# Reordering and pairwise interleaving of the seven up-projection products, with the matching schedule changes on the Scalar, Vector and GpSimd engines

A Trainium2 kernel in raw Bass, reviewed for correctness before it was run.

## The reference

~~~python
import math
import jax, jax.numpy as jnp
from jax import lax
import numpy as np
D_MODEL = 1024
BATCH = 1
SEQ = 512
DEPTH = 2
DEC_BATCH = 8
DEC_SEQ = 8
PAST_LEN = 4096
PAGE_SIZE = 128
CONV_WIDTH = 512
CONV_K = 3
RET_HEADS = 4
RET_DK = 128
RET_DV = 256
RET_QK_WIDTH = RET_HEADS * RET_DK
RET_V_WIDTH = RET_HEADS * RET_DV
RET_CHUNK = 128
MEM_LEN = 256
MEM_HEADS = 4
MEM_HEAD_DIM = 128
MEM_WIDTH = MEM_HEADS * MEM_HEAD_DIM
N_BRANCH = 3
D_FF = 4 * D_MODEL
ROPE_BASE = 10000.0
LN_EPS = 1e-5
GN_EPS = 1e-6
DEEPNORM_ALPHA = (2 * DEPTH) ** 0.25
DEEPNORM_BETA = (8 * DEPTH) ** -0.25
SPLITS = (CONV_WIDTH, CONV_WIDTH, CONV_WIDTH, RET_QK_WIDTH, RET_QK_WIDTH,
          RET_V_WIDTH, RET_V_WIDTH, MEM_WIDTH, N_BRANCH * D_MODEL)
IN_WIDTH = sum(SPLITS)
kernel_name = "hybrid_conv_retention_memory_deepnorm_step"
def layer_norm(x, g, b):
    xf = x.astype(jnp.float32)
    mu = xf.mean(-1, keepdims=True)
    var = jnp.square(xf - mu).mean(-1, keepdims=True)
    y = (xf - mu) * lax.rsqrt(var + LN_EPS) * g.astype(jnp.float32) + b.astype(jnp.float32)
    return y.astype(x.dtype)
def rotary(x, pos):
    half = x.shape[-1] // 2
    inv = ROPE_BASE ** (-jnp.arange(half, dtype=jnp.float32) / half)
    ang = pos.astype(jnp.float32)[:, None] * inv[None, :]
    cos = jnp.cos(ang)[None, :, None, :]
    sin = jnp.sin(ang)[None, :, None, :]
    xf = x.astype(jnp.float32)
    x1, x2 = xf[..., :half], xf[..., half:]
    return jnp.concatenate([x1 * cos - x2 * sin, x1 * sin + x2 * cos], axis=-1)
def short_conv(u, buf, w):
    t = u.shape[1]
    full = jnp.concatenate([buf.astype(u.dtype), u], axis=1)
    y = full[:, 0:t] * w[0]
    for j in range(1, CONV_K):
        y = y + full[:, j:j + t] * w[j]
    return y, full[:, -(CONV_K - 1):]
def retention(q, k, v, s0):
    b, t, h, _ = q.shape
    c = RET_CHUNK if t % RET_CHUNK == 0 else t
    n = t // c
    log_g = jnp.log1p(-jnp.exp2(-5.0 - jnp.arange(h, dtype=jnp.float32)))
    idx = jnp.arange(c, dtype=jnp.float32)
    rel = idx[:, None] - idx[None, :]
    causal = rel >= 0
    dmask = jnp.where(causal[None], jnp.exp(jnp.where(causal, rel, 0.0)[None] * log_g[:, None, None]), 0.0)
    q_decay = jnp.exp((idx + 1.0)[None, :] * log_g[:, None])
    k_decay = jnp.exp((c - 1.0 - idx)[None, :] * log_g[:, None])
    chunk_decay = jnp.exp(c * log_g)
    def to_chunks(a):
        return a.reshape(b, n, c, h, a.shape[-1]).transpose(1, 0, 3, 2, 4)
    def step(s, inp):
        qi, ki, vi = inp
        scores = jnp.einsum('bhid,bhjd->bhij', qi, ki) * dmask[None]
        o = (jnp.einsum('bhij,bhje->bhie', scores, vi)
             + jnp.einsum('bhid,bhde->bhie', qi, s) * q_decay[None, :, :, None])
        s = (s * chunk_decay[None, :, None, None]
             + jnp.einsum('bhjd,bhje->bhde', ki * k_decay[None, :, :, None], vi))
        return s, o
    s_final, o = lax.scan(step, s0, (to_chunks(q), to_chunks(k), to_chunks(v)))
    o = o.transpose(1, 0, 3, 2, 4).reshape(b, t, h, v.shape[-1])
    return o, s_final
def mem_kv(mem, w_mem_kv_l):
    b, m, _ = mem.shape
    kv = mem @ w_mem_kv_l
    k, v = jnp.split(kv, 2, axis=-1)
    return (k.reshape(b, m, MEM_HEADS, MEM_HEAD_DIM), v.reshape(b, m, MEM_HEADS, MEM_HEAD_DIM))
def mem_attention(q, mk, mv):
    s = jnp.einsum('bthd,bmhd->bhtm', q, mk).astype(jnp.float32) * (MEM_HEAD_DIM ** -0.5)
    p = jax.nn.softmax(s, axis=-1).astype(mv.dtype)
    return jnp.einsum('bhtm,bmhd->bthd', p, mv)
def trunk_layer(x, pos, conv_buf, ret_state, mk, mv, w_in, b_gate, conv_w, ret_gn_g,
                w_conv_out, w_ret_out, w_mem_out, w_out, ln1_g, ln1_b, w_up, w_down, ln2_g, ln2_b):
    b, t, _ = x.shape
    split_idx = np.cumsum(np.array(SPLITS))[:-1].tolist()
    proj = x @ w_in
    cb, cc, ch, rq, rk, rv, rg, mq, gl = jnp.split(proj, split_idx, axis=-1)
    conv_y, new_buf = short_conv(cc * ch, conv_buf, conv_w)
    a_out = (cb * conv_y) @ w_conv_out
    q = rotary(rq.reshape(b, t, RET_HEADS, RET_DK), pos)
    k = rotary(rk.reshape(b, t, RET_HEADS, RET_DK), pos) * (RET_DK ** -0.5)
    v = rv.reshape(b, t, RET_HEADS, RET_DV).astype(jnp.float32)
    o, new_state = retention(q, k, v, ret_state.astype(jnp.float32))
    mu = o.mean(-1, keepdims=True)
    var = jnp.square(o - mu).mean(-1, keepdims=True)
    o = ((o - mu) * lax.rsqrt(var + GN_EPS)).reshape(b, t, RET_V_WIDTH) * ret_gn_g.astype(jnp.float32)
    b_out = (jax.nn.silu(rg.astype(jnp.float32)) * o).astype(x.dtype) @ w_ret_out
    m_out = mem_attention(mq.reshape(b, t, MEM_HEADS, MEM_HEAD_DIM), mk, mv).reshape(b, t, MEM_WIDTH) @ w_mem_out
    g = jax.nn.sigmoid((gl + b_gate).astype(jnp.float32)).astype(x.dtype).reshape(b, t, N_BRANCH, D_MODEL)
    merged = g[:, :, 0] * a_out + g[:, :, 1] * b_out + g[:, :, 2] * m_out
    x = layer_norm(DEEPNORM_ALPHA * x + merged @ w_out, ln1_g, ln1_b)
    hdn = jnp.square(jax.nn.relu(x @ w_up))
    x = layer_norm(DEEPNORM_ALPHA * x + hdn @ w_down, ln2_g, ln2_b)
    return x, new_buf, new_state.astype(ret_state.dtype)
def setup_inputs(seed: int = 0) -> dict:
    key = jax.random.key(seed)
    ks = jax.random.split(key, 24)
    f32 = jnp.float32
    nrm = lambda k, shape, scale: jax.random.normal(k, shape, f32) * scale
    return {
        "x_prompt": nrm(ks[0], (BATCH, SEQ, D_MODEL), 1.0),
        "x_sample": nrm(ks[1], (DEC_BATCH, DEC_SEQ, D_MODEL), 1.0),
        "cache_mem_k": nrm(ks[2], (DEPTH, DEC_BATCH, MEM_LEN, MEM_HEADS, MEM_HEAD_DIM), 1.0),
        "cache_mem_v": nrm(ks[3], (DEPTH, DEC_BATCH, MEM_LEN, MEM_HEADS, MEM_HEAD_DIM), 1.0),
        "state_conv": nrm(ks[4], (DEPTH, DEC_BATCH, CONV_K - 1, CONV_WIDTH), 1.0),
        "state_ret": nrm(ks[5], (DEPTH, DEC_BATCH, RET_HEADS, RET_DK, RET_DV), RET_DK ** -0.5),
        "mem_prompt": nrm(ks[6], (BATCH, MEM_LEN, D_MODEL), 1.0),
        "w_in": nrm(ks[7], (DEPTH, D_MODEL, IN_WIDTH), D_MODEL ** -0.5),
        "b_gate": nrm(ks[8], (DEPTH, N_BRANCH * D_MODEL), 0.02),
        "conv_w": nrm(ks[9], (DEPTH, CONV_K, CONV_WIDTH), CONV_K ** -0.5),
        "ret_gn_g": 1.0 + nrm(ks[10], (DEPTH, RET_V_WIDTH), 0.02),
        "w_conv_out": nrm(ks[11], (DEPTH, CONV_WIDTH, D_MODEL), CONV_WIDTH ** -0.5),
        "w_ret_out": nrm(ks[12], (DEPTH, RET_V_WIDTH, D_MODEL), RET_V_WIDTH ** -0.5),
        "w_mem_out": nrm(ks[13], (DEPTH, MEM_WIDTH, D_MODEL), MEM_WIDTH ** -0.5),
        "w_out": nrm(ks[14], (DEPTH, D_MODEL, D_MODEL), DEEPNORM_BETA * D_MODEL ** -0.5),
        "w_mem_kv": nrm(ks[15], (DEPTH, D_MODEL, 2 * MEM_WIDTH), D_MODEL ** -0.5),
        "ln1_g": 1.0 + nrm(ks[16], (DEPTH, D_MODEL), 0.02),
        "ln1_b": nrm(ks[17], (DEPTH, D_MODEL), 0.02),
        "w_up": nrm(ks[18], (DEPTH, D_MODEL, D_FF), D_MODEL ** -0.5),
        "w_down": nrm(ks[19], (DEPTH, D_FF, D_MODEL), DEEPNORM_BETA * D_FF ** -0.5),
        "ln2_g": 1.0 + nrm(ks[20], (DEPTH, D_MODEL), 0.02),
        "ln2_b": nrm(ks[21], (DEPTH, D_MODEL), 0.02),
    }
def reference(x_prompt, x_sample, cache_mem_k, cache_mem_v, state_conv, state_ret, mem_prompt,
              w_in, b_gate, conv_w, ret_gn_g, w_conv_out, w_ret_out, w_mem_out, w_out, w_mem_kv,
              ln1_g, ln1_b, w_up, w_down, ln2_g, ln2_b):
    pos_p = jnp.arange(x_prompt.shape[1], dtype=jnp.int32)
    pos_s = PAST_LEN + jnp.arange(x_sample.shape[1], dtype=jnp.int32)
    bp = x_prompt.shape[0]
    xp, xs = x_prompt, x_sample
    mk_list, mv_list, cp_list, rp_list, cs_list, rs_list = [], [], [], [], [], []
    for l in range(DEPTH):
        lw = (w_in[l], b_gate[l], conv_w[l], ret_gn_g[l], w_conv_out[l], w_ret_out[l], w_mem_out[l],
              w_out[l], ln1_g[l], ln1_b[l], w_up[l], w_down[l], ln2_g[l], ln2_b[l])
        mk_p, mv_p = mem_kv(mem_prompt, w_mem_kv[l])
        conv0 = jnp.zeros((bp, CONV_K - 1, CONV_WIDTH), xp.dtype)
        ret0 = jnp.zeros((bp, RET_HEADS, RET_DK, RET_DV), state_ret.dtype)
        xp, cbuf_p, rst_p = trunk_layer(xp, pos_p, conv0, ret0, mk_p, mv_p, *lw)
        xs, cbuf_s, rst_s = trunk_layer(xs, pos_s, state_conv[l], state_ret[l],
                                        cache_mem_k[l], cache_mem_v[l], *lw)
        mk_list.append(mk_p)
        mv_list.append(mv_p)
        cp_list.append(cbuf_p)
        rp_list.append(rst_p)
        cs_list.append(cbuf_s)
        rs_list.append(rst_s)
    return (xp, xs, jnp.stack(mk_list), jnp.stack(mv_list), jnp.stack(cp_list),
            jnp.stack(rp_list), jnp.stack(cs_list), jnp.stack(rs_list))
_drawn_inputs = setup_inputs
def setup_inputs(seed=0):
    import zlib
    import numpy as np
    out = dict(_drawn_inputs(seed))
    spreads = {}
    factors = {'b_gate': 8.0, 'ret_gn_g': 8.0}
    for name, (base, spread) in spreads.items():
        noise = np.random.default_rng([zlib.crc32(name.encode()), seed]).standard_normal(out[name].shape)
        drawn = base * np.exp(spread * noise) if base else spread * noise
        out[name] = __import__('jax').numpy.asarray(drawn.astype(out[name].dtype))
    for name, factor in factors.items():
        out[name] = (out[name] * factor).astype(out[name].dtype)
    return out
~~~

## The kernel before

This version passed the check below.

Parts that the change does not touch are left out, as marked.

~~~python
import numpy as np
import concourse.bass as bass
from concourse import mybir
F32 = mybir.dt.float32
F32R = mybir.dt.float32r
ALU = mybir.AluOpType
ACT = mybir.ActivationFunctionType
AX = mybir.AxisListType
DEPTH = 2
D = 1024
SEQ, NB, TS = 512, 8, 8
NS = NB * TS
N = NS + SEQ
HALF = N // 2
P = 128
KT = D // P
CW, H, DK, DV, ML = 512, 4, 128, 256, 256
CHUNK = 128
NCH = SEQ // CHUNK
ALPHA = (2 * DEPTH) ** 0.25
LN_EPS, GN_EPS = 1e-5, 1e-6
ATT_SCALE = P ** -0.5
RET_SCALE = DK ** -0.5
LOG_G = [float(np.log1p(-np.exp2(-5.0 - h))) for h in range(H)]
G_CHUNK = [float(np.exp(CHUNK * g)) for g in LOG_G]
G_TS = [float(np.exp(TS * g)) for g in LOG_G]
PAD = NB * (TS + 2) + SEQ + 2
C_CB, C_CC, C_CH, C_RQ, C_MQ, C_GATE = 0, 512, 1024, 1536, 4608, 5120
T_RQK, T_RV, T_RG, T_RO, T_KV, T_MQ, T_CC, T_CH, T_CB = 0, 8, 16, 24, 40, 48, 52, 56, 60
T_AM, T_WO, T_FF, TILES = 64, 96, 104, 168
STATE_RING = 6
SEVEN = ((0, 0), (1, 0), (None, 1), (None, 2), (1, 1), (None, 3), (None, 4))
GRP = NB // 2
GT = GRP * TS
KV_RING = 5
SHIFT_TILES = 2
LAST_BY_POOL = (2, 3)
RING = 4
PIECE = KT * P
K_COS = 0
K_SIN = K_COS + N
K_DMP = K_SIN + N
K_DMS = K_DMP + H * P
K_QDP = K_DMS + H * NS
K_QDS = K_QDP + H * P
K_KDP = K_QDS + H * NS
K_KDS = K_KDP + H
K_ID = K_KDS + H * GRP
K_MEAN = K_ID + P
K_ALL = K_MEAN + P
V_BG, V_GN, V_CONV, V_LG1, V_LB1, V_LG2, V_LB2 = 0, 24, 32, 44, 52, 60, 68
V_ALL = 76
SIDE = [[("v", 0)], [("v", 1)], [("v", 1)], [("v", 1)]]
# ... lines 54 to 74 left out
def layers(nc, xT, memT, kT_cache, v_cache, conv_state, ret_state, w_in, w_conv_out, w_ret_out,
# ... lines 76 to 105 left out
    S = place("S", [P, H, DV], F32, a_r + 8192)
# ... lines 107 to 187 left out
    gp = nc.alloc_psum_tensor("gp", [P, 4, 512], F32)
    qb = nc.alloc_psum_tensor("qb", [P, 4, 512], F32)
    def pair(par):
        return gp[:, 2 * par:2 * par + 2, 0:HALF]
    COLS = (slice(0, HALF), slice(HALF, N))
# ... lines 193 to 254 left out
    relu_in = sem("relu_in")
    s_made, s_high, s_split = sem("s_made"), sem("s_high"), sem("s_split")
    b12_in, t_made, t_high, t_split = sem("b12_in"), sem("t_made"), sem("t_high"), sem("t_split")
    raw_high, raw_split = sem("raw_high"), sem("raw_split")
    prod_done, part_in, quarter_made = sem("prod_done"), sem("part_in"), sem("quarter_made")
    act_made, act_high = sem("act_made"), sem("act_high")
    hid_ready = sem("hid_ready")
    km_out, st_out, tail_out, y_out = sem("km_out"), sem("st_out"), sem("tail_out"), sem("y_out")
    def filled(eng, l, bank, tag):
        eng.wait_ge(side_full[bank], use(l, bank, tag))
    def drained(eng, l, bank, tag):
        eng.wait_ge(side_free[bank], use(l, bank, tag) + 1)
    def tile_is_done(eng, l, t):
        eng.wait_ge(tile_done, l * TILES + t + 1 + RING)
    def pair_no(l, g, p):
        return (l * 3 + g - 1) * 4 + p
    def square_of(h, k):
        if h == 1 and k >= 6:
            return var[:, COLS[1]] if k == 6 else sq_more[:, :]
        return sq[:, k % 2, COLS[h]]
    def seven_slot(w, n):
        return w[:, n // 2, n % 2 * 4 * P:(n % 2 + 1) * 4 * P].rearrange("p (k c) -> p k c", k=4)
    def value_rows(w, s, k):
        return w[:, s, k * 4 * P:(k + 1) * 4 * P]
    def value_bank(j, t):
        if j == 0:
            return gp[:, t - 1, :] if t else qb[:, 0, :]
        return (gp[:, 3, :], qb[:, 2, :], qb[:, 3, :], qb[:, 1, :], gp[:, 2, :])[t]
    def quarter(p, k_half, column):
        return stage[:, p % 2, 4 * k_half:4 * k_half + 4, column * P:(column + 1) * P]
    def pair_landed(eng, l, g, p):
        t = T_FF + 16 * g + 2 * p
        eng.wait_ge(stage_full[p % 2], l * (TILES * 4) + (t - t % 4) * 4 + 16)
    def seven_free(eng, l, g, p, n):
        if p == 0:
            tile_is_done(eng, l, T_FF + 16 * g - 4 + n // 2)
        else:
            eng.wait_ge(prod_done, 7 * pair_no(l, g, p - 1) + n + 1)
    def t_sum(i):
        return qb[:, i, :].rearrange("p (k c) -> p k c", k=4)
    def relu_of(p):
        return (relu, relu_odd)[p % 2]
    block_cm = nc.Block()
    block = block_cm.__enter__()
    @block.sync
    def _(sp):
        def load(l, t, half, src, after=None):
            sp.wait_ge(split_done, l * TILES + (t + 2 if after is None else after))
            rows = src.shape[0] * src.shape[1] // P
            sp.dma_start(stage[:, half, 0:rows, :], src.rearrange("l (k p) c -> p (l k) c", p=P)).then_inc(stage_full[half], 16)
        def four(l, t, w, col, rows=slice(0, D), after=None):
            for i in range(2):
                load(l, t + 2 * i, i, w[bass.ds(l, 1), rows, bass.ds(col + i * 2 * P, 2 * P)], after)
        def value_loads(l, t, col):
            for s in range(RING):
                sp.wait_ge(split_done, l * TILES + t + (4 if t == T_RV else s + 1))
                for half in range(2):
                    src = w_in[bass.ds(l, 1), bass.ds(2 * s * P, 2 * P), bass.ds(col + half * 2 * P, 2 * P)]
                    sp.dma_start(stage[:, half, 2 * s:2 * s + 2, :],
                                 src.rearrange("l (k p) c -> p (l k) c", p=P)).then_inc(value_in[s], 16)
        def x_pair(h, p):
            rows = slice(2 * p * P, (2 * p + 2) * P)
            return dict(out=r[:, 2 * p:2 * p + 2, COLS[h]], in_=xT[rows, COLS[h]].rearrange("(k p) c -> p k c", p=P))
        for q in range(KT):
            rows = slice(q % 4 * 2 * P, (q % 4 + 1) * 2 * P)
            src = w_in[0:1, rows, C_RQ + q // 4 * 2 * P:C_RQ + (q // 4 + 1) * 2 * P]
            sp.dma_start(stage[:, q // 4, q % 4 * 2:q % 4 * 2 + 2, :],
                         src.rearrange("l (k p) c -> p (l k) c", p=P)).then_inc(first_in[q], 16)
# ... lines 323 to 358 left out
        sp.wait_ge(y_out, 32 * KT)
        sp.wait_ge(km_out, 32 * DEPTH)
        sp.wait_ge(st_out, 16 * DEPTH)
        sp.wait_ge(tail_out, 16 * DEPTH)
        for i in range(STATE_RING):
            sp.wait_ge(s_out_done[i], 16 * state_loads(i) * DEPTH)
    @block.gpsimd
    def _(pool):
        pool.sem_inc(split_done, RING)
        def split_four(l, first, rows=(KT, KT), high_made=False, behind=None):
            n = l * TILES + first
            for s in range(RING):
                if behind is None:
                    pool.wait_ge(tile_done, n + s + 1)
                else:
                    pool.wait_ge(prod_done, 7 * behind[1] + min(2 * s + 2, 7))
                    if s == 1:
                        for i in (1, 0):
                            hidden_low(l, behind[0], 2, i)
                if s % 2 == 0 and not high_made:
                    pool.wait_ge(stage_full[s // 2], l * (TILES * 4) + first * 4 + 16)
                pool.sem_inc(split_begun, 1)
                nk = rows[s // 2]
                raw = stage[:, s // 2, 0:nk, (s % 2) * P:(s % 2 + 1) * P]
                hi, lo = (w[:, s, 0:nk * P].rearrange("p (k c) -> p k c", k=nk) for w in (w_hi, w_lo))
                if not high_made:
                    nc.gpsimd.tensor_scalar(hi, raw, 1.0, 1.0, ALU.mult, ALU.mult).then_inc(hi_done, 1)
                pool.wait_ge(hi_done, n + s + 1)
                for k in range(0, nk, 2):
                    ins = nc.gpsimd.tensor_tensor(lo[:, k:k + 2, :], raw[:, k:k + 2, :],
                                                  hi[:, k:k + 2, :].bitcast(F32), ALU.subtract)
                ins.then_inc(split_done, 1)
        def split_rows(l, first):
            n = l * TILES + first
            for s in range(RING):
                pool.wait_ge(tile_done, n + s + 1)
                pool.wait_ge(value_in[s], l * 64 + (first - T_RV) * 8 + 32)
                for k in range(2):
                    hi, lo = (value_rows(w, s, k).rearrange("p (a c) -> p a c", a=2) for w in (w_hi, w_lo))
                    raw = stage[:, :, 2 * s + k, :]
                    ins = nc.gpsimd.tensor_scalar(hi, raw, 1.0, 1.0, ALU.mult, ALU.mult)
                ins.then_inc(hi_done, 1)
                pool.wait_ge(hi_done, n + s + 1)
                for k in range(2):
                    hi, lo = (value_rows(w, s, k).rearrange("p (a c) -> p a c", a=2) for w in (w_hi, w_lo))
                    raw = stage[:, :, 2 * s + k, :]
                    for half in range(2):
                        ins = nc.gpsimd.tensor_tensor(lo[:, half, :], raw[:, half, :], hi[:, half, :].bitcast(F32),
                                                      ALU.subtract)
                ins.then_inc(split_done, 1)
            for half in range(2):
                pool.sem_inc(stage_full[half], 16)
        def raw_low(l, g, p, i):
            n = (0, 1, 4)[i]
            q = pair_no(l, g, p)
            raw = quarter(p, *SEVEN[n])
            hi, lo = seven_slot(w_hi, n), seven_slot(w_lo, n)
            pool.wait_ge(raw_high, 3 * q + i + 1)
            for k in (0, 2):
                ins = nc.gpsimd.tensor_tensor(lo[:, k:k + 2, :], raw[:, k:k + 2, :], hi[:, k:k + 2, :].bitcast(F32),
                                              ALU.subtract)
            ins.then_inc(raw_split, 1)
        def hidden_low(l, g, p, i):
            pool.wait_ge(act_high, 2 * pair_no(l, g, p) + 2 - i)
            nc.gpsimd.tensor_tensor(b_lo[:, 2 * p + i, :], relu_of(p)[:, i, :], b_hi[:, 2 * p + i, :].bitcast(F32),
                                    ALU.subtract).then_inc(hid_ready, 1)
        def layer(l, last):
# ... lines 426 to 441 left out
            for g in range(1, 4):
                for p in range(4):
# ... lines 444 to 449 left out
                    raw_low(l, g, p, 2)
                    pool.wait_ge(raw_split, 3 * pair_no(l, g, p) + 3)
                    pool.wait_ge(t_made, 4 * pair_no(l, g, p) + 4)
                    pool.sem_inc(hi_done, 2)
                    pool.sem_inc(split_done, 2)
# ... lines 455 to 458 left out
        for q in range(KT):
            pool.wait_ge(first_hi, q + 1)
            for k in (q % 4 * 2, q % 4 * 2 + 1):
                hi, lo = (w[:, q // 4 * 2:q // 4 * 2 + 2, k * P:(k + 1) * P] for w in (w_hi, w_lo))
# ... lines 463 to 465 left out
            if q % 4 == 3:
                pool.wait_ge(first_split, q + 1)
                pool.sem_inc(stage_full[q // 4], 16)
                pool.sem_inc(hi_done, 2)
# ... lines 470 to 472 left out
        for h in range(2):
            pool.wait_ge(last_mean_in[h], 1)
            for k in range(LAST_BY_POOL[h], KT):
                nc.gpsimd.tensor_tensor(r[:, k, COLS[h]], r[:, k, COLS[h]], racc[:, COLS[h]],
                                        ALU.subtract).then_inc(last_centred[h], 1)
    @block.tensor
    def _(pe):
        mm = nc.tensor.matmul
        pe.sem_inc(tile_done, RING)
        def turns(ks, by_half):
            if by_half:
                return [(k, n, half) for half in range(2) for k in ks for n in range(3)]
            return [(k, n, half) for k in ks for n in range(3) for half in range(2)]
        def product(l, t, half_t, i, hi, lo, nk=KT, wait_k=None, within=None, by_half=False):
            pe.wait_ge(split_done, l * TILES + t + 1 + RING)
            pe.wait_ge(pair_free[i % 2], l * (TILES // 2) + half_t + 1)
            order, last = turns(range(nk), by_half), None
            for at, (k, n, half) in enumerate(order):
                if wait_k is not None and n == half == 0:
                    wait_k(k)
                w, x = ((w_hi, hi), (w_hi, lo), (w_lo, hi))[n]
# ... lines 494 to 498 left out
        def half_product(l, t, part):
# ... lines 500 to 507 left out
            if part == 1:
                last.then_inc(tile_done, 1)
        def half_rows(j, half, hi, lo, ks):
            for k in ks:
                for n, (w, x) in enumerate(((w_hi, hi), (w_hi, lo), (w_lo, hi))):
# ... lines 513 to 555 left out
        def x_count(l, t):
            return l * 16 + (8 if t >= T_FF else 0)
        def closing_four(l, t, x, hi, lo):
            for j in range(4):
                may_start_a(l, t, j)
                half_rows(j, 0, hi, lo, range(KT)).then_inc(half_done, 1)
            for j in range(4):
                pe.wait_ge(added_a, l * 8 + 4 * x + j + 1)
# ... lines 564 to 568 left out
        def tiles_of(buf, first=None):
            def get(k, half):
                if first is None:
                    return buf[:, k, half * HALF:(half + 1) * HALF]
                return buf[:, bass.ds(first + k, 1), half * HALF:(half + 1) * HALF].rearrange("p a b -> p (a b)")
            return get
        X = (tiles_of(x_hi), tiles_of(x_lo))
        B = (tiles_of(b_hi), tiles_of(b_lo))
        M = (tiles_of(m_hi), tiles_of(m_lo))
        def take(l, bank, tag):
            pe.wait_ge(side_free[bank], use(l, bank, tag))
        def f32(out, lhsT, rhs, start=True, stop=True, shared=False):
            return mm(out, lhsT, rhs, start=start, stop=stop, **({"skip_group_check": True} if shared else {}))
        def average(bank, rows, start=True, stop=True):
            last = f32(qb[:, bank, 0:HALF], per_d, rows, start=start, stop=stop)
            if stop:
# ... lines 585 to 621 left out
        for l in range(DEPTH):
# ... lines 623 to 831 left out
            Z = (tiles_of(b_hi, 0), tiles_of(b_lo, 0))
            Y = (tiles_of(b_hi, 4), tiles_of(b_lo, 4))
            def gate_of(n, within=None, by_half=False):
                t = T_AM + 4 * (n // 2) + n % 2
                product(l, t, t // 2, n % 2, *X, within=within, by_half=by_half)
            def out_of(n, by_half=False):
                t = T_AM + 4 * (n // 2) + 2 + n % 2
                product(l, t, t // 2, 2 + n % 2, *(Y if n >= KT else Z), nk=4, by_half=by_half)
# ... lines 840 to 943 left out
                gate_of(n + 1)
                out_of(n)
                out_of(n + 1)
            for i in range(4):
                product(l, T_WO + i, (T_WO + i) // 2, i, *M,
                        wait_k=(lambda k: pe.wait_ge(m_ready, l * 8 + k + 1)) if i == 0 else None,
                        within=(lambda: norm_shift(l, 0)) if i == SHIFT_TILES else None)
            closing_four(l, T_WO + 4, 0, *M)
            def seven_products(g, p):
                q, half_t = pair_no(l, g, p), (T_FF + 16 * g + 2 * p) // 2
                a, b, c = (0, 3)[p % 2], 2, 1
                def rows_of(k_half, half):
                    return [[x[:, 4 * k_half + k, COLS[half]] for k in range(4)] for x in (x_hi, x_lo)]
                def rows_sum(i):
                    return [[x[:, i, k, :] for k in range(4)] for x in (s_hi, s_lo)]
                def one(n, bank, rows, start):
                    hi, lo = rows
                    for k in range(4):
                        for m, (w, x) in enumerate(((w_hi, hi), (w_hi, lo), (w_lo, hi))):
                            last = mm(gp[:, bank, 0:HALF], seven_slot(w, n)[:, k, :], x[k], start=(start and k == m == 0),
                                      stop=(k == 3 and m == 2), **({} if start else {"skip_group_check": True}))
                    last.then_inc(prod_done, 1)
                pe.wait_ge(raw_split, 3 * q + 1)
                pe.wait_ge(pair_free[0], l * (TILES // 2) + half_t + 1)
                one(0, a, rows_of(0, 0), True)
                pe.wait_ge(raw_split, 3 * q + 2)
                pe.wait_ge(pair_free[1], l * (TILES // 2) + half_t + 1)
                one(1, b, rows_of(1, 0), True)
                if g == 1 and p == 0:
                    pe.wait_ge(s_split, l * 4 + 4)
                pe.wait_ge(t_split, 4 * q + 1)
                one(2, c, rows_sum(0), True)
                pe.wait_ge(t_split, 4 * q + 2)
                pe.wait_ge(part_in, 4 * q + 1)
                one(3, a, rows_sum(1), False)
                pe.wait_ge(raw_split, 3 * q + 3)
                pe.wait_ge(part_in, 4 * q + 2)
                one(4, c, rows_sum(3), False)
                pe.wait_ge(t_split, 4 * q + 3)
                pe.wait_ge(part_in, 4 * q + 3)
                one(5, a, rows_sum(2), False)
                pe.wait_ge(t_split, 4 * q + 4)
                pe.wait_ge(quarter_made, 4 * q + 1)
                one(6, b, rows_of(1, 1), True)
                pe.sem_inc(tile_done, 2)
            def mlp(g, first=False, last=False):
                if first:
                    four_a(l, T_FF, ks_between=lambda: norm_stats(l, 0, 1))
                    four_b(l, T_FF, relu_a)
                    for i in range(4, 8):
                        product(l, T_FF + i, (T_FF + i) // 2, i, *X)
                else:
                    for p in range(4):
                        seven_products(g, p)
                for i in range(4 if last else 8):
                    product(l, g * 16 + T_FF + 8 + i, g * 8 + (T_FF + 8 + i) // 2, i, *B,
                            wait_k=(lambda k: pe.wait_ge(hid_ready, l * 32 + g * 8 + (k + 1 if first else k // 2 * 2 + 2)
                                                         + 2)) if i == 0 else None, by_half=(g > 0 and i == 1),
                            within=(lambda: norm_shift(l, 1)) if last and i == SHIFT_TILES else None)
                if last:
                    closing_four(l, TILES - 4, 1, *B)
# ... lines 1005 to 1010 left out
    def _(act):
        act_fn = nc.scalar.activation
        for p in range(KT // 2):
            rows = slice(2 * p * P, (2 * p + 2) * P)
            act.dma_start(r[:, 2 * p:2 * p + 2, COLS[0]],
                          xT[rows, COLS[0]].rearrange("(k p) c -> p k c", p=P)).then_inc(x_in[0][p], 16)
        def first_x(h, k):
            if k % 2 == 0:
                act.wait_ge(x_in[h][k // 2], 16)
            act_fn(x_hi[:, k, COLS[h]], r[:, k, COLS[h]], ACT.Copy).then_inc(x_cast[h], 1)
        for q in range(KT):
            act.wait_ge(first_in[q], 16)
            hi = w_hi[:, q // 4 * 2:q // 4 * 2 + 2, q % 4 * 2 * P:(q % 4 + 1) * 2 * P]
            act_fn(hi.rearrange("p s (k c) -> p k s c", k=2),
                   stage[:, q // 4, q % 4 * 2:q % 4 * 2 + 2, :].rearrange("p k (s c) -> p k s c", s=2),
                   ACT.Copy).then_inc(first_hi, 1)
# ... lines 1027 to 1037 left out
        for l in range(DEPTH):
# ... lines 1039 to 1051 left out
            def rot_first_half(l, j):
                act.wait_ge(half_done, l * 16 + j + 1)
                act.wait_ge(rot_done, l * 8 + 2)
                turn(l, j, lambda p: gp[p, j, 0:HALF], rot4[:, j]).then_inc(rot_a, 1)
            if l == 0:
                for j in range(4):
# ... lines 1058 to 1064 left out
            for j in range(4):
                tile_is_done(act, l, T_RQK + j)
                act.wait_ge(rot_a_done, l * 4 + j + 1)
                turn(l, j, lambda p: gp[p, j, 0:HALF], rot4[:, j]).then_inc(rot_in, 1)
                act.wait_ge(rot_in, l * 8 + j + 1)
                act.sem_inc(pair_free[j // 2], 1)
# ... lines 1071 to 1085 left out
            act.wait_ge(values_done, l * 2 + 1)
            act_fn(v[:, 3:5, cols[0]], gp[:, 2:4, :], ACT.Copy).then_inc(v_ready, 1)
            act.wait_ge(v_ready, l * 5 + 1)
            act.sem_inc(pair_free[1], 2)
            act_fn(v[:, 1:3, cols[0]], gp[:, 0:2, :], ACT.Copy).then_inc(v_ready, 1)
            act.wait_ge(v_ready, l * 5 + 2)
            act.sem_inc(pair_free[0], 4)
# ... lines 1093 to 1104 left out
            act.wait_ge(values_done, l * 2 + 2)
            act_fn(v[:, 4, cols[1]], gp[:, 2, :], ACT.Copy).then_inc(v_ready, 1)
            act.wait_ge(v_ready, l * 5 + 5)
            act.sem_inc(pair_free[1], 1)
            tile_is_done(act, l, T_RV + 7)
            act_fn(v_low[:, cols[1]], gp[NS:P, 3, :], ACT.Copy).then_inc(v_low_in, 1)
            def sigmoid(i):
                tile_is_done(act, l, T_RG + i)
# ... lines 1113 to 1179 left out
            for i in range(4):
                tile_is_done(act, l, T_KV + i)
                act_fn(km[:, i, :], gp[:, 2 * (i % 2), 0:ML], ACT.Copy).then_inc(km_ready, 1)
                act.wait_ge(km_ready, l * 8 + i + 1)
                act.sem_inc(pair_free[i % 2], 1)
                weights_high(T_KV + 4 + i)
            for i in (0, 2):
                tile_is_done(act, l, T_KV + 5 + i)
                for m in range(2):
                    act_fn(vm[:, m, i * P:(i + 2) * P], gp[:, i + m, 0:2 * P], ACT.Copy).then_inc(km_ready, 1)
                    act.wait_ge(km_ready, l * 8 + 4 + i + m + 1)
                    act.sem_inc(pair_free[i // 2], 1)
# ... lines 1192 to 1356 left out
            def relu_first_half(j):
                act.wait_ge(half_done, l * 16 + 8 + j + 1)
                act.wait_ge(hid_ready, l * 32 + 2)
                act_fn(relu4[:, j, :], gp[:, j, 0:HALF], ACT.Relu).then_inc(relu_a, 1)
            act_fn(lb1_scaled[:, :], vec[:, V_LB1:V_LB1 + KT], ACT.Copy, scale=ALPHA).then_inc(lb1_in, 1)
            norm(0, relu_first_half)
# ... lines 1363 to 1374 left out
            for j in range(4):
                tile_is_done(act, l, T_FF + j)
                act.wait_ge(hidden_a, l * 4 + j + 1)
                act_fn(relu4[:, j, :], gp[:, j, 0:HALF], ACT.Relu).then_inc(relu_in, 1)
                act.wait_ge(relu_in, l * 8 + j + 1)
                act.sem_inc(pair_free[j // 2], 1)
# ... lines 1381 to 1384 left out
            def sums_high(k):
                act.wait_ge(s_made, l * 4 + k + 1)
                if k:
                    act.wait_ge(s_split, l * 4 + k)
                act_fn(s_hi[:, :, k, :], s_raw[:, :, :], ACT.Copy).then_inc(s_high, 1)
            def raw_to_bank(g, p):
                q = pair_no(l, g, p)
                pair_landed(act, l, g, p)
                if q:
                    act.wait_ge(t_split, 4 * q - 1)
                act_fn(t_sum(2), quarter(p, 0, 1), ACT.Copy).then_inc(b12_in, 1)
            def seven_high(g, p, n):
                q = pair_no(l, g, p)
                seven_free(act, l, g, p, n)
                k_half, i = SEVEN[n]
                if k_half is not None:
                    act_fn(seven_slot(w_hi, n), quarter(p, k_half, i), ACT.Copy).then_inc(raw_high, 1)
                else:
                    act.wait_ge(t_made, 4 * q + i)
                    act_fn(seven_slot(w_hi, n), t_sum((0, 1, 2, 3)[i - 1]), ACT.Copy).then_inc(t_high, 1)
            def keep_part(q, n, bank, i):
                act.wait_ge(prod_done, 7 * q + n + 1)
                if q:
                    act.wait_ge(quarter_made, 4 * (q - 1) + 4)
                act_fn(part[:, i, :], gp[:, bank, 0:HALF], ACT.Copy).then_inc(part_in, 1)
            def hidden_high(g, p, i):
                q = pair_no(l, g, p)
                act.wait_ge(act_made, 2 * q + 2 - i)
                act_fn(b_hi[:, 2 * p + i, :], relu_of(p)[:, i, :], ACT.Copy).then_inc(act_high, 1)
            for g in range(1, 4):
                if g == 1:
                    sums_high(0)
                    sums_high(1)
                raw_to_bank(g, 0)
                if g == 1:
                    sums_high(2)
                for n in range(7):
                    if g == 1 and n == 6:
                        sums_high(3)
                    seven_high(g, 0, n)
                for p in range(4):
                    q, a, more = pair_no(l, g, p), (0, 3)[p % 2], p < 3
                    if more:
                        raw_to_bank(g, p + 1)
                    keep_part(q, 0, a, 0)
                    if more:
                        seven_high(g, p + 1, 0)
                    if p:
                        hidden_high(g, p - 1, 0)
                    if more:
                        seven_high(g, p + 1, 1)
                    keep_part(q, 2, 1, 1)
                    if more:
                        seven_high(g, p + 1, 2)
                    keep_part(q, 3, a, 2)
                    if more:
                        seven_high(g, p + 1, 3)
                        seven_high(g, p + 1, 4)
                    keep_part(q, 5, a, 3)
                    if more:
                        seven_high(g, p + 1, 5)
                    hidden_high(g, p, 1)
                    if more:
                        seven_high(g, p + 1, 6)
                hidden_high(g, 3, 0)
            norm(1, (lambda j: rot_first_half(l + 1, j)) if l < DEPTH - 1 else (lambda j: None))
    @block.vector
    def _(dve):
        vec_ = nc.vector
        steps = [0]
        def link(ins):
            steps[0] += 1
            ins.then_inc(dve_step, 1)
            dve.wait_ge(dve_step, steps[0])
        def split(hi, lo, x):
            link(vec_.tensor_copy(hi, x))
            return vec_.tensor_tensor(lo, x, hi.bitcast(F32), ALU.subtract)
        vec_.memset(qT[:, 0, 0:2 * P], 0.0).then_inc(zeros_in, 1)
        for i in range(2):
            dve.sem_inc(pair_free[i], 1)
# ... lines 1465 to 1476 left out
        for l in range(DEPTH):
# ... lines 1478 to 1675 left out
            for i in range(4):
# ... lines 1677 to 1679 left out
                split(b_hi[:, i, :], b_lo[:, i, :], cc[:, i, :]).then_inc(z_ready, 1)
            def maxima(n, view, rows):
                link(vec_.reduce_max(mx[:, n % 2, 0:rows], view, axis=AX.X))
                vec_.tensor_scalar(nb[:, n % 2, 0:rows], mx[:, n % 2, 0:rows], -ATT_SCALE, None, ALU.mult).then_inc(nb_ready, 1)
            def scores(b0):
                return qb[:, b0:b0 + 2, :].rearrange("p a (b c) -> p (a b) c", b=2)
            def normalise(n, buf, rows):
                link(vec_.reciprocal(ri[:, n % 2, 0:rows], rs[:, n % 2, 0:rows]))
                for t in range(rows):
# ... lines 1689 to 1757 left out
            def norm(x, ahead):
# ... lines 1759 to 1776 left out
                def add_half(h, k):
                    j = k - 4
                    half = vec_.tensor_tensor
                    if h == 0:
                        dve.wait_ge(half_done, l * 16 + 4 + 8 * x + j + 1)
                        half(r[:, k, COLS[0]], r[:, k, COLS[0]], gp[:, j, 0:HALF], ALU.add).then_inc(added_a, 1)
                        dve.wait_ge(added_a, n * 4 + j + 1)
                    else:
                        tile_is_done(dve, l, t0 + k)
                        half(r[:, k, COLS[1]], r[:, k, COLS[1]], gp[:, j, 0:HALF], ALU.add).then_inc(pair_free[j // 2], 1)
                        dve.wait_ge(pair_free[j // 2], l * (TILES // 2) + (t0 + 4) // 2 + 1 + j % 2 + 1)
                def half_sums(h, k):
# ... lines 1789 to 1925 left out
            def row_sums_low(k):
                dve.wait_ge(s_high, l * 4 + k + 1)
                vec_.tensor_tensor(s_lo[:, :, k, :], s_raw[:, :, :], s_hi[:, :, k, :].bitcast(F32),
                                   ALU.subtract).then_inc(s_split, 1)
                dve.wait_ge(s_split, l * 4 + k + 1)
            def weight_sum(g, p, i):
                q = pair_no(l, g, p)
                minus = vec_.tensor_tensor
                if i == 1:
                    pair_landed(dve, l, g, p)
                    dve.wait_ge(b12_in, q + 1)
                    ins = minus(t_sum(0), t_sum(2), quarter(p, 0, 0), ALU.subtract)
                elif i == 2:
                    ins = minus(t_sum(1), quarter(p, 1, 1), t_sum(0), ALU.subtract)
                elif i == 3:
                    ins = minus(t_sum(2), quarter(p, 1, 1), t_sum(2), ALU.subtract)
                else:
                    ins = minus(t_sum(3), quarter(p, 1, 0), t_sum(1), ALU.subtract)
                ins.then_inc(t_made, 1)
                dve.wait_ge(t_made, 4 * q + i)
            def sum_low(g, p, i):
                q, n = pair_no(l, g, p), (2, 3, 5, 6)[i - 1]
                dve.wait_ge(t_high, 4 * q + i)
                vec_.tensor_tensor(seven_slot(w_lo, n), t_sum(i - 1), seven_slot(w_hi, n).bitcast(F32),
                                   ALU.subtract).then_inc(t_split, 1)
            def quarter_out(g, p, which):
                q = pair_no(l, g, p)
                t, a = relu_of(p), (0, 3)[p % 2]
                n, parts, i, bank, column, half = ((2, 1, 0, 2, 0, 0), (5, 3, 2, 1, 1, 0),
                                                   (6, 4, 1, a, 1, 1), (7, 4, 3, 2, 0, 1))[which]
                if which == 0:
                    dve.wait_ge(hid_ready, l * 32 + g * 8 + max(2 * p - 2, 0) + 2)
                dve.wait_ge(prod_done, 7 * q + n)
                dve.wait_ge(part_in, 4 * q + parts)
                vec_.tensor_tensor(t[:, column, COLS[half]], part[:, i, :], gp[:, bank, 0:HALF],
                                   ALU.add).then_inc(quarter_made, 1)
                dve.wait_ge(quarter_made, 4 * q + which + 1)
                if which % 2:
                    dve.sem_inc(pair_free[which // 2], 1)
            def squared(p, i):
                t = relu_of(p)[:, i, :]
                vec_.scalar_tensor_tensor(t, t, 0.0, t, ALU.max, ALU.mult).then_inc(act_made, 1)
            def up_projection(g):
                for p in range(4):
                    more = p < 3
                    if more:
                        weight_sum(g, p + 1, 1)
                    quarter_out(g, p, 0)
                    if more:
                        sum_low(g, p + 1, 1)
                        weight_sum(g, p + 1, 2)
                        weight_sum(g, p + 1, 3)
                        sum_low(g, p + 1, 2)
                        weight_sum(g, p + 1, 4)
                    quarter_out(g, p, 1)
                    quarter_out(g, p, 2)
                    squared(p, 1)
                    if more:
                        sum_low(g, p + 1, 3)
                    quarter_out(g, p, 3)
                    squared(p, 0)
                    if more:
                        sum_low(g, p + 1, 4)
                dve.wait_ge(hid_ready, l * 32 + g * 8 + 6 + 2)
                for i in (1, 0):
                    dve.wait_ge(act_high, 2 * pair_no(l, g, 3) + 2 - i)
                    vec_.tensor_tensor(b_lo[:, 6 + i, :], relu_odd[:, i, :], b_hi[:, 6 + i, :].bitcast(F32),
                                       ALU.subtract).then_inc(hid_ready, 1)
            for j in range(4):
                dve.wait_ge(relu_a, l * 4 + j + 1)
                hidden(j, relu4[:, j, :], COLS[0]).then_inc(hidden_a, 1)
            for j in range(4):
                dve.wait_ge(relu_in, l * 8 + j + 1)
                hidden(j, relu4[:, j, :], COLS[1]).then_inc(hid_ready, 1)
            for i in range(4, 8):
                dve.wait_ge(relu_in, l * 8 + i + 1)
                hidden(i, relu[:, i % 2, :], slice(0, N)).then_inc(hid_ready, 1)
            dve.wait_ge(r_ready, l * 8 + 8)
            for g in range(4):
                if g:
                    up_projection(g)
                if g < 3:
                    for m in range(KT):
                        down(g, m)
                        if g == 0:
                            (row_sums_low if m % 2 else row_sums)(m // 2)
                        if m == 4:
                            weight_sum(g + 1, 0, 1)
                        elif m == 5:
                            sum_low(g + 1, 0, 1)
                            weight_sum(g + 1, 0, 2)
                            weight_sum(g + 1, 0, 3)
                            sum_low(g + 1, 0, 2)
                            weight_sum(g + 1, 0, 4)
                        elif m == 6:
                            sum_low(g + 1, 0, 3)
                    sum_low(g + 1, 0, 4)
            norm(1, lambda m: None)
            if l < DEPTH - 1:
                for h in range(2):
                    dve.wait_ge(x_ready[h], l * 16 + 24)
    block_cm.__exit__(None, None, None)
def state_loads(slot):
    return len(range(slot, NB, STATE_RING))
def kv_loads(slot):
    return len(range(slot, 2 * NB, KV_RING))
def shape_table():
    t = np.zeros((P, K_ALL), np.float32)
    pos = np.concatenate([np.tile(4096 + np.arange(TS), NB), np.arange(SEQ)]).astype(np.float32)
# ... lines 2035 to 2054 left out
def kernel(**inputs):
# ... lines 2056 to 2078 left out
    args = [nc.dram_tensor(f"in_{n}", x.shape, F32, kind="ExternalInput").ap() for n, x in ins.items()]
    args += [nc.dram_tensor(f"out_{n}", s, F32, kind="ExternalOutput").ap() for n, s in outs.items()]
# ... lines 2081 to 2091 left out
~~~

## The change

The MLP up-projection computes each pair of column tiles with seven products in place of eight. The change lets TensorE run two products at once in different PSUM banks, alternating their matmuls, and picks an order per pair: `IN_TURN` for the very first, `BY_TWO` in the steady state, and `ENDING` for the last pair of a group. `nth` turns a product number into its place in that order, so every wait on `prod_done` follows the order in use. The Scalar and Vector programs are rearranged so that the second weight slot, the fourth weight sum and the quarter outputs are ready when the new order needs them.

~~~diff
--- before.py
+++ after.py
@@ -28,8 +28,11 @@
 C_CB, C_CC, C_CH, C_RQ, C_MQ, C_GATE = 0, 512, 1024, 1536, 4608, 5120
 T_RQK, T_RV, T_RG, T_RO, T_KV, T_MQ, T_CC, T_CH, T_CB = 0, 8, 16, 24, 40, 48, 52, 56, 60
 T_AM, T_WO, T_FF, TILES = 64, 96, 104, 168
 STATE_RING = 6
+IN_TURN = ((0,), (1,), (2,), (3,), (4,), (5,), (6,))
+BY_TWO = ((0, 2), (1,), (3, 4), (6,), (5,))
+ENDING = ((0, 2), (1,), (3,), (4,), (5,), (6,))
 SEVEN = ((0, 0), (1, 0), (None, 1), (None, 2), (1, 1), (None, 3), (None, 4))
 GRP = NB // 2
 GT = GRP * TS
 KV_RING = 5
@@ -284,13 +287,17 @@
         return stage[:, p % 2, 4 * k_half:4 * k_half + 4, column * P:(column + 1) * P]
     def pair_landed(eng, l, g, p):
         t = T_FF + 16 * g + 2 * p
         eng.wait_ge(stage_full[p % 2], l * (TILES * 4) + (t - t % 4) * 4 + 16)
+    def steps_of(g, p):
+        return IN_TURN if (g, p) == (1, 0) else ENDING if p == 3 else BY_TWO
+    def nth(g, p, n):
+        return sum(steps_of(g, p), ()).index(n) + 1
     def seven_free(eng, l, g, p, n):
         if p == 0:
             tile_is_done(eng, l, T_FF + 16 * g - 4 + n // 2)
         else:
-            eng.wait_ge(prod_done, 7 * pair_no(l, g, p - 1) + n + 1)
+            eng.wait_ge(prod_done, 7 * pair_no(l, g, p - 1) + nth(g, p - 1, n))
     def t_sum(i):
         return qb[:, i, :].rearrange("p (k c) -> p k c", k=4)
     def relu_of(p):
         return (relu, relu_odd)[p % 2]
@@ -370,9 +377,9 @@
             for s in range(RING):
                 if behind is None:
                     pool.wait_ge(tile_done, n + s + 1)
                 else:
-                    pool.wait_ge(prod_done, 7 * behind[1] + min(2 * s + 2, 7))
+                    pool.wait_ge(prod_done, 7 * behind[1] + max(nth(behind[0], 3, n) for n in range(2 * s, min(2 * s + 2, 7))))
                     if s == 1:
                         for i in (1, 0):
                             hidden_low(l, behind[0], 2, i)
                 if s % 2 == 0 and not high_made:
@@ -955,37 +962,48 @@
                 def rows_of(k_half, half):
                     return [[x[:, 4 * k_half + k, COLS[half]] for k in range(4)] for x in (x_hi, x_lo)]
                 def rows_sum(i):
                     return [[x[:, i, k, :] for k in range(4)] for x in (s_hi, s_lo)]
-                def one(n, bank, rows, start):
-                    hi, lo = rows
+                factors = {0: (a, rows_of(0, 0), True), 1: (b, rows_of(1, 0), True), 2: (c, rows_sum(0), True),
+                           3: (a, rows_sum(1), False), 4: (c, rows_sum(3), False), 5: (a, rows_sum(2), False),
+                           6: (b, rows_of(1, 1), True)}
+                def together(*products):
                     for k in range(4):
-                        for m, (w, x) in enumerate(((w_hi, hi), (w_hi, lo), (w_lo, hi))):
-                            last = mm(gp[:, bank, 0:HALF], seven_slot(w, n)[:, k, :], x[k], start=(start and k == m == 0),
-                                      stop=(k == 3 and m == 2), **({} if start else {"skip_group_check": True}))
-                    last.then_inc(prod_done, 1)
-                pe.wait_ge(raw_split, 3 * q + 1)
-                pe.wait_ge(pair_free[0], l * (TILES // 2) + half_t + 1)
-                one(0, a, rows_of(0, 0), True)
-                pe.wait_ge(raw_split, 3 * q + 2)
-                pe.wait_ge(pair_free[1], l * (TILES // 2) + half_t + 1)
-                one(1, b, rows_of(1, 0), True)
-                if g == 1 and p == 0:
-                    pe.wait_ge(s_split, l * 4 + 4)
-                pe.wait_ge(t_split, 4 * q + 1)
-                one(2, c, rows_sum(0), True)
-                pe.wait_ge(t_split, 4 * q + 2)
-                pe.wait_ge(part_in, 4 * q + 1)
-                one(3, a, rows_sum(1), False)
-                pe.wait_ge(raw_split, 3 * q + 3)
-                pe.wait_ge(part_in, 4 * q + 2)
-                one(4, c, rows_sum(3), False)
-                pe.wait_ge(t_split, 4 * q + 3)
-                pe.wait_ge(part_in, 4 * q + 3)
-                one(5, a, rows_sum(2), False)
-                pe.wait_ge(t_split, 4 * q + 4)
-                pe.wait_ge(quarter_made, 4 * q + 1)
-                one(6, b, rows_of(1, 1), True)
+                        for m in range(3):
+                            for n in products:
+                                bank, (hi, lo), start = factors[n]
+                                w, x = ((w_hi, hi), (w_hi, lo), (w_lo, hi))[m]
+                                ins = mm(gp[:, bank, 0:HALF], seven_slot(w, n)[:, k, :], x[k], start=(start and k == m == 0),
+                                         stop=(k == 3 and m == 2), **({} if start else {"skip_group_check": True}))
+                                if k == 3 and m == 2:
+                                    ins.then_inc(prod_done, 1)
+                def ready(n):
+                    if n == 0:
+                        pe.wait_ge(raw_split, 3 * q + 1)
+                        pe.wait_ge(pair_free[0], l * (TILES // 2) + half_t + 1)
+                    elif n == 1:
+                        pe.wait_ge(raw_split, 3 * q + 2)
+                        pe.wait_ge(pair_free[1], l * (TILES // 2) + half_t + 1)
+                    elif n == 2:
+                        if g == 1 and p == 0:
+                            pe.wait_ge(s_split, l * 4 + 4)
+                        pe.wait_ge(t_split, 4 * q + 1)
+                    elif n == 3:
+                        pe.wait_ge(t_split, 4 * q + 2)
+                        pe.wait_ge(part_in, 4 * q + 1)
+                    elif n == 4:
+                        pe.wait_ge(raw_split, 3 * q + 3)
+                        pe.wait_ge(part_in, 4 * q + 2)
+                    elif n == 5:
+                        pe.wait_ge(t_split, 4 * q + 3)
+                        pe.wait_ge(part_in, 4 * q + 3)
+                    else:
+                        pe.wait_ge(t_split, 4 * q + 4)
+                        pe.wait_ge(quarter_made, 4 * q + 1)
+                for products in steps_of(g, p):
+                    for n in products:
+                        ready(n)
+                    together(*products)
                 pe.sem_inc(tile_done, 2)
             def mlp(g, first=False, last=False):
                 if first:
                     four_a(l, T_FF, ks_between=lambda: norm_stats(l, 0, 1))
@@ -1399,12 +1417,13 @@
                 k_half, i = SEVEN[n]
                 if k_half is not None:
                     act_fn(seven_slot(w_hi, n), quarter(p, k_half, i), ACT.Copy).then_inc(raw_high, 1)
                 else:
-                    act.wait_ge(t_made, 4 * q + i)
+                    act.wait_ge(t_made, 4 * q + (4 if i == 2 else i))
                     act_fn(seven_slot(w_hi, n), t_sum((0, 1, 2, 3)[i - 1]), ACT.Copy).then_inc(t_high, 1)
-            def keep_part(q, n, bank, i):
-                act.wait_ge(prod_done, 7 * q + n + 1)
+            def keep_part(g, p, n, bank, i):
+                q = pair_no(l, g, p)
+                act.wait_ge(prod_done, 7 * q + nth(g, p, n))
                 if q:
                     act.wait_ge(quarter_made, 4 * (q - 1) + 4)
                 act_fn(part[:, i, :], gp[:, bank, 0:HALF], ACT.Copy).then_inc(part_in, 1)
             def hidden_high(g, p, i):
@@ -1422,31 +1441,31 @@
                     if g == 1 and n == 6:
                         sums_high(3)
                     seven_high(g, 0, n)
                 for p in range(4):
-                    q, a, more = pair_no(l, g, p), (0, 3)[p % 2], p < 3
+                    a, more = (0, 3)[p % 2], p < 3
                     if more:
                         raw_to_bank(g, p + 1)
-                    keep_part(q, 0, a, 0)
+                    keep_part(g, p, 0, a, 0)
+                    keep_part(g, p, 2, 1, 1)
+                    if p:
+                        hidden_high(g, p - 1, 1)
                     if more:
+                        seven_high(g, p + 1, 2)
                         seven_high(g, p + 1, 0)
                     if p:
                         hidden_high(g, p - 1, 0)
                     if more:
                         seven_high(g, p + 1, 1)
-                    keep_part(q, 2, 1, 1)
-                    if more:
-                        seven_high(g, p + 1, 2)
-                    keep_part(q, 3, a, 2)
+                    keep_part(g, p, 3, a, 2)
                     if more:
                         seven_high(g, p + 1, 3)
                         seven_high(g, p + 1, 4)
-                    keep_part(q, 5, a, 3)
+                    keep_part(g, p, 5, a, 3)
                     if more:
                         seven_high(g, p + 1, 5)
-                    hidden_high(g, p, 1)
-                    if more:
                         seven_high(g, p + 1, 6)
+                hidden_high(g, 3, 1)
                 hidden_high(g, 3, 0)
             norm(1, (lambda j: rot_first_half(l + 1, j)) if l < DEPTH - 1 else (lambda j: None))
     @block.vector
     def _(dve):
@@ -1950,13 +1969,13 @@
                                    ALU.subtract).then_inc(t_split, 1)
             def quarter_out(g, p, which):
                 q = pair_no(l, g, p)
                 t, a = relu_of(p), (0, 3)[p % 2]
-                n, parts, i, bank, column, half = ((2, 1, 0, 2, 0, 0), (5, 3, 2, 1, 1, 0),
-                                                   (6, 4, 1, a, 1, 1), (7, 4, 3, 2, 0, 1))[which]
+                n, parts, i, bank, column, half = ((1, 1, 0, 2, 0, 0), (4, 3, 2, 1, 1, 0),
+                                                   (5, 4, 1, a, 1, 1), (6, 4, 3, 2, 0, 1))[which]
                 if which == 0:
                     dve.wait_ge(hid_ready, l * 32 + g * 8 + max(2 * p - 2, 0) + 2)
-                dve.wait_ge(prod_done, 7 * q + n)
+                dve.wait_ge(prod_done, 7 * q + nth(g, p, n))
                 dve.wait_ge(part_in, 4 * q + parts)
                 vec_.tensor_tensor(t[:, column, COLS[half]], part[:, i, :], gp[:, bank, 0:HALF],
                                    ALU.add).then_inc(quarter_made, 1)
                 dve.wait_ge(quarter_made, 4 * q + which + 1)
@@ -1974,16 +1993,20 @@
                     if more:
                         sum_low(g, p + 1, 1)
                         weight_sum(g, p + 1, 2)
                         weight_sum(g, p + 1, 3)
-                        sum_low(g, p + 1, 2)
                         weight_sum(g, p + 1, 4)
                     quarter_out(g, p, 1)
+                    if more:
+                        sum_low(g, p + 1, 2)
                     quarter_out(g, p, 2)
-                    squared(p, 1)
                     if more:
+                        quarter_out(g, p, 3)
                         sum_low(g, p + 1, 3)
-                    quarter_out(g, p, 3)
+                        squared(p, 1)
+                    else:
+                        squared(p, 1)
+                        quarter_out(g, p, 3)
                     squared(p, 0)
                     if more:
                         sum_low(g, p + 1, 4)
                 dve.wait_ge(hid_ready, l * 32 + g * 8 + 6 + 2)
@@ -2014,10 +2037,10 @@
                         elif m == 5:
                             sum_low(g + 1, 0, 1)
                             weight_sum(g + 1, 0, 2)
                             weight_sum(g + 1, 0, 3)
+                            weight_sum(g + 1, 0, 4)
                             sum_low(g + 1, 0, 2)
-                            weight_sum(g + 1, 0, 4)
                         elif m == 6:
                             sum_low(g + 1, 0, 3)
                     sum_low(g + 1, 0, 4)
             norm(1, lambda m: None)
~~~

## The check

The check is the build for the chip, then a run in the instruction-level simulator with its race detector on. The run must end, and the outputs must be finite and agree with the reference within bounds. The ways it can end:

A. it passes
B. a data race: two accesses to the same memory (SBUF, PSUM or DRAM) that nothing orders, a PSUM bank conflict among them
C. a semaphore race: a wait that different increments can meet, or an increment or clear that is not ordered with a wait and can change what the wait sees
D. deadlock or hang: instructions wait on each other for ever, whether the build finds the cycle, the simulator stops, or the run times out
E. NaN or inf turns up in an output or on the way
F. wrong values: finite, but they differ from the reference by more than the check allows
G. a read of memory that was never written or still holds another tile's data, or an access out of bounds
H. the build refuses the kernel: no space, an operand or instruction that the hardware rules do not allow, or a check of the builder such as low-precision accumulation
I. the chip stops the program with an error

## The review, before the run

**`prod_done` counts.** `together` increments at `k == 3 and m == 2`, once per product, in the order of the flattened steps.
- `BY_TWO` flattens to 0,2,1,3,4,6,5 and `ENDING` to 0,2,1,3,4,5,6. Both are permutations of seven, so `7 * q` stays the right base.
- `quarter_out` used counts 2,5,6,7. It now names products 1,4,5,6 through `nth`, which are the same products.
- `split_four` with `behind` waits under `ENDING` for 3, 4, 6 and 7. These are the maxima over slots (0,1), (2,3), (4,5) and (6).
- `seven_free` uses the order of pair p-1. All waits are covered.

**gp banks.** a alternates between 0 and 3, b is 2, c is 1. The interleaved products (0,2) and (3,4) always lie in banks a and c, so one `start` does not clear the other's written bits.
- Product 2 now runs before product 1. Bank c was last read by `quarter_out(...,1)`, which raises `pair_free[0]`, and `ready(0)` waits for that first.
- For p = 0, banks 0 and 1 are the same pair, so the one wait covers both.
- Product 3 waits for part 1, product 4 for part 2 and product 5 for part 3. `keep_part` still runs as 0,2,3,5, so these numbers keep their meaning.
- Product 6 ahead of 5 overwrites b only after `quarter_made, 4 * q + 1`.
- `keep_part(3)` may read a while product 4's last matmul writes c, which is a different bank.
- The next pair's product 1 waits for `pair_free[1]`, raised after quarter 3.

**qb banks.** The PSUM page of the Trainium skill counts two engines reading one bank quadrant together as a collision. `weight_sum` 4 reads `t_sum(1)` and now comes before `sum_low` 2, so it could meet ScalarE's copy of that bank. The change to `4 * q + (4 if i == 2 else i)` makes ScalarE wait until sum 4 is done. VectorE's own read then waits for `t_high`.
- Bank 0: `sum_low` 1 waits for `t_high` before sum 2 reads it.
- Bank 2: `raw_to_bank` waits for `t_split, 4 * q - 1`, which is the previous `sum_low` 3.
- Bank 3: written by sum 4, read by ScalarE after `t_made` 4, then by `sum_low` 4.

**Order of shared counters.** ScalarE fills the next pair's slots as 2,0,1,3,4,5,6. `raw_high` therefore still counts 0,1,4 and `t_high` still counts 2,3,5,6. Quarters stay 0,1,2,3 in both branches. `squared` and `hidden_high` both go column 1, then column 0.

**Deadlock, steady state.**
- The (0,2) step needs the previous trip's quarter 1, `sum_low` 1 and a raw split.
- ScalarE's slot 2 needs that step and `weight_sum` 1. `sum_low` 1, then sums 2 to 4, follow. Slot 3 waits for sum 4, which does not need slot 3.
- Product 6 needs the previous trip's `sum_low` 4 and this trip's quarter 0. Product 5 needs `keep_part(3)`. Quarters 2 and 3 come after both.
- `hidden_high(p-1, 1)` moved into trip p and needs only VectorE's trip p-1. Every edge points backwards.
- For p = 0, sums 2 to 4 sit at m = 5 ahead of `sum_low` 2, so slot 3's stronger wait can be met.

**Buffers.**
- `part` is rewritten only after `quarter_made, 4 * (q - 1) + 4`.
- `relu_of(p)` waits for `hid_ready` of pair p-2.
- `stage` is released after `raw_split` 3 and `t_made` 4, which cover every reader.
- The down tiles after p = 3 use banks freed by quarters 1 and 3. Quarter 2 still precedes quarter 3.

**Numerics.** Each bank sums the same products in the same order, so results are unchanged.

**Least trusted.** The GpSimd lines between `for p in range(4)` and `raw_low(l, g, p, 2)` are not shown. Pair 2 is handled in `split_four`, so the loop most likely runs `hidden_low` two pairs late. The moved `hidden_high` still comes before what that needs. If the lag were one pair and placed before `raw_low(…, 0)`, it would deadlock.

Chances: A 87, B 4, C 1, D 5, E 0.5, F 1.5, G 0.5, H 0.5, I 0.
Forecast: A.

## The result

The version passed the check. It also gave the right result on a Trainium2 chip.

## Which parts matter

Each of these was run through the same check:

- the change without its part at lines 292 to 374 (from `eng.wait_ge(prod_done, 7 * pair_no(l, g, p - 1) + n + 1)`) of the kernel before: failed with a data race ("RaceCondition: Single-core race (core 0) / WRITE(w_hi_50) without proper synchronization with prior op READ(w_hi_50) which is PE instruction #5676, but this WRITE is only synchronized with PE instructions through #5674. / Prior Instruction I-8571 :  PE Matmult out=[dt.float32@gp_set+1024:[[2048, 128], [1, 288]]] in=[dt.float32r@x_lo_53_set+2304:[[4608, 128], [1, 288]], dt.float32r@w_hi_50_set+512:[[4096, 128], [1, 128]]] start_tensor_calc=False stop_tensor_calc=False tile_size=(128, 128) tile_position=(0, 0) ")

## Why

The version passes, and it gave the right result on a Trainium2 chip. One left-out run tests the change. The rest below is argued from the code.

**Counts on `prod_done`.** The new orders are permutations of seven products, and `together` attaches one increment to each product's last matmul. The base `7 * q` therefore still holds, but a number now means a place in the order. `nth` makes that translation.

The left-out run put back both old waits, in `seven_free` and in `split_four`, and it raced. The operands in the message identify the read:
- `gp` at +1024 in rows of 2048 is bank 2, which is `b`.
- `x_lo` at +2304 is 4 × 576, so it is row 4, first half, which is `rows_of(1, 0)`.
- `w_hi` at +512 in rows of 4096 is the second half of slot 0, which is `seven_slot(w, 1)` with k = 0.

So the read belongs to product 1.

The old `split_four` wait gives 2, 4, 6 and 7, while `ENDING` needs 3, 4, 6 and 7. Only the first differs. At count 2, products 0 and 2 are done but product 1 is not, and tile slot 0 holds the weights of products 0 and 1.

The old `seven_free` wait alone looks harmless by reading (not run):
- ScalarE fills slot 2 before slot 1. Its old wait for count 3 already covers product 1 in `BY_TWO`.
- Slot 5 would wait for 6 instead of 7, but `keep_part(g, p, 5, a, 3)` has just waited for 7.

The message does not name the writing engine, and the `split_four` call is among the lines left out. That the race came from `split_four` is therefore a strong inference, not a proof.

**Interleaved accumulation.** (0, 2) and (3, 4) use banks a and c, with a being 0 or 3 and c being 1. A `start` in one bank leaves the other's sum alone. Pairing two products of one bank, such as 0 and 3, would have hung: `ready(3)` waits for part 1, which `keep_part` copies after product 0 is done, and product 0 would be in the same step (not run).

**Bank c, now written before product 1.** For p > 0 the old value is last read by `quarter_out` 1, which then increments `pair_free[0]`. `ready(0)` waits for that before the (0, 2) step. Putting product 2 in a step of its own ahead of product 0 would have lost this order (not run).

**Weight sums in `qb`.** Sum 4 reads `t_sum(1)` and now precedes `sum_low` 2, whose `t_high` wait used to put ScalarE's read first. The new `4 * q + (4 if i == 2 else i)` holds ScalarE until sum 4 is done. With the old number, ScalarE and VectorE could read one PSUM bank at once. The Trainium skill's PSUM page counts that as a collision (not run).

**Progress.** Slot 3 waits for sum 4, and sum 4 needs no slot 3. At p = 0 sum 4 was moved ahead of `sum_low` 2. Left behind it, `sum_low` 2 would stand first in VectorE's program and wait for `t_high`, while ScalarE's copy waits for sum 4, which comes later in that same program. That would be a deadlock (not run).

**Product 6 before 5.** Product 6 overwrites bank b after `quarter_made, 4 * q + 1`. Quarter 0 waits for product 1, part 1 and, through `hid_ready`, the hidden tiles of earlier pairs, none of which needs this pair's product 5.

**Not settled.** The GpSimd loop lines left out were not traced. The pass shows only that they fit. Nothing shown measures any gain in speed.

## On a chip

The chip run shown returned the right result, so the open points are other timings between engines and whether the new order is faster; nothing shown measures either. The Trainium skill's PSUM page says the hardware does not arbitrate bank collisions, so safety there rests on the code's waits, such as the one for sum 4.

## The review in hindsight

The forecast was right. The deciding step was working out `split_four` under `ENDING`: "3, 4, 6 and 7. These are the maxima over slots (0,1), (2,3), (4,5) and (6)." The left-out run, which raced on product 1's weights, fits exactly that first number.

The review's closing words on the counts, "All waits are covered", left out a useful comparison. The old formula gives 2, 4, 6 and 7, so only one `split_four` number differs. On ScalarE, the order of its own calls already hides the old `seven_free` numbers. That comparison would have shown which translated wait carries weight.

The wait for `t_made` 4 was tied correctly to the moved weight sum, and the p = 0 move was checked against it. The place named as least trusted, the GpSimd lines left out, held in both the simulator and the chip run.

## What to carry to other kernels

When work that increments one counter is reordered, any wait on that counter may change meaning even though the total stays the same. List for each waiter the old number, the new number and the buffer it protects, including waiters on other engines that refill the buffer after the loop. Putting back the old numbers, too small by one where they fell short, was enough here for the race detector to report a write over weights still being read. When a VectorE read of a PSUM bank is moved, check which wait kept other engines off that bank, because two engines reading one bank quadrant at once is a collision too.
